# A change to a kernel

A Trainium2 kernel in raw Bass. Each change is traced through the code before it is run; then its result is given, and at the end why.

## The inputs

From the reference program:

~~~python
D_MODEL = 1024
BATCH = 1
SEQ = 256
DEPTH = 2
N_META = 16
CHUNK = 128
RET_HEADS = 8
RET_DK = D_MODEL // (2 * RET_HEADS)
RET_DV = 2 * RET_DK
SB_HEADS = 8
SB_DH = D_MODEL // (2 * SB_HEADS)
D_FF = ((8 * D_MODEL // 3 + 255) // 256) * 256
ROPE_BASE = 10000.0
EPS = 1e-6
COL_SIZES = [RET_HEADS * RET_DK, RET_HEADS * RET_DK, RET_HEADS * RET_DV, RET_HEADS * RET_DV,
             SB_HEADS * SB_DH, SB_HEADS * SB_DH, SB_HEADS * SB_DH, D_MODEL, D_MODEL]
D_IN = int(sum(COL_SIZES))
SPLITS = [int(s) for s in np.cumsum(COL_SIZES)[:-1]]
kernel_name = "hybrid_retention_stickbreaking_macaron"
_drawn_inputs = setup_inputs
def setup_inputs(seed: int = 0) -> dict:
    key = jax.random.key(seed)
    ks = jax.random.split(key, 20)
    f32 = jnp.float32
    def w(k, shape, fan_in):
        return jax.random.normal(k, shape, f32) * fan_in ** -0.5
    def gain(k, shape):
        return 1.0 + 0.01 * jax.random.normal(k, shape, f32)
    return {
        "x": jax.random.normal(ks[0], (BATCH, SEQ, D_MODEL), f32),
        "meta": jax.random.normal(ks[1], (N_META, D_MODEL), f32),
        "ffn1_norm": gain(ks[2], (DEPTH, D_MODEL)),
        "ffn1_w_gu": w(ks[3], (DEPTH, D_MODEL, 2 * D_FF), D_MODEL),
        "ffn1_w_down": w(ks[4], (DEPTH, D_FF, D_MODEL), D_FF),
        "mix_norm": gain(ks[5], (DEPTH, D_MODEL)),
        "w_in": w(ks[6], (DEPTH, D_MODEL, D_IN), D_MODEL),
        "ret_gn": gain(ks[7], (DEPTH, RET_HEADS * RET_DV)),
        "w_ret_proj": w(ks[8], (DEPTH, RET_HEADS * RET_DV, D_MODEL), RET_HEADS * RET_DV),
        "w_sb_proj": w(ks[9], (DEPTH, SB_HEADS * SB_DH, D_MODEL), SB_HEADS * SB_DH),
        "w_out": w(ks[10], (DEPTH, D_MODEL, D_MODEL), D_MODEL),
        "ffn2_norm": gain(ks[11], (DEPTH, D_MODEL)),
        "ffn2_w_gu": w(ks[12], (DEPTH, D_MODEL, 2 * D_FF), D_MODEL),
        "ffn2_w_down": w(ks[13], (DEPTH, D_FF, D_MODEL), D_FF),
        "final_norm": gain(ks[14], (D_MODEL,)),
    }
def setup_inputs(seed=0):
    import zlib
    import numpy as np
    out = dict(_drawn_inputs(seed))
    spreads = {}
    factors = {'ffn1_norm': 7.91, 'mix_norm': 5.114, 'ret_gn': 8.0, 'ffn2_norm': 8.0, 'final_norm': 5.756}
    for name, (base, spread) in spreads.items():
        noise = np.random.default_rng([zlib.crc32(name.encode()), seed]).standard_normal(out[name].shape)
        drawn = base * np.exp(spread * noise) if base else spread * noise
        out[name] = __import__('jax').numpy.asarray(drawn.astype(out[name].dtype))
    for name, factor in factors.items():
        out[name] = (out[name] * factor).astype(out[name].dtype)
    return out
~~~

## The kernel

This version passes the check below. Parts that the changes do not touch are left out, as marked.

~~~python
from contextlib import ExitStack
import concourse.bass as bass
import numpy as np
from concourse import mybir
F32 = mybir.dt.float32
F32R = mybir.dt.float32r
ALU = mybir.AluOpType
ACT = mybir.ActivationFunctionType
P = 128
D = 1024
DEPTH = 2
N_META = 16
SEQ = 256
T = N_META + SEQ
HEADS = 8
DK = 64
DV = 128
D_FF = 2816
EPS = 1e-6
DC = D // P
FC = D_FF // P
ITERS = FC // 2
BLOCKS = 8
# ... lines 24 to 39 stand in the diff
S_Y = 2 * U_Y
S_OUT = S_Y + len(Y_STEPS)
MIX = S_OUT + 8
OUT_BANKS = [6, 4, 0, 2]
OUT_AFTER = [None, 5, 6, 7]
PER_LAYER = 2 * FFN + MIX
UNITS = U_Y - U_V + len(Y_UNITS)
# ... lines 47 to 56 stand in the diff
            return ctx.enter_context(nc.sbuf_tensor(name, shape, dt))
        def sem(name):
            return ctx.enter_context(nc.semaphore(name))
        raw = sb("raw", [P, RING, PIECE])
        w_hi = sb("w_hi", [P, RING, PIECE], F32R)
        w_lo = sb("w_lo", [P, RING, PIECE], F32R)
        h = sb("h", [P, DC, T])
        xh = sb("xh", [P, DC, T], F32R)
        xl = sb("xl", [P, DC, T], F32R)
        gh = sb("gh", [P, FC, T], F32R)
# ... lines 67 to 80 stand in the diff
        gain = sb("gain", [P, 3 * DEPTH + 1, DC])
        gn_gain = sb("gn_gain", [P, DEPTH, HEADS])
        eps = sb("eps", [P, 1])
        scl = sb("scl", [P, 2, T])
        act = sb("act", [P, 2, T])
# ... lines 86 to 88 left out
        ssq = sb("ssq", [P, 2, T])
        ms = sb("ms", [P, T])
        r = sb("r", [P, T])
        dec = sb("dec", [P, SCORES])
        ro = sb("ro", [P, T])
        rs, rr = gv[:, 0, :], gv[:, 1, :]
        rs_hi, rs_lo = gh[:, MERGE_C, :], gl[:, MERGE_C, :]
        r_cos, r_sin = scl[:, 0, :], scl[:, 1, :]
        rn = xg[:, 1, 0, :]
        sa = ssq[:, :, :].rearrange("p a t -> p (a t)")[:, 0:SCORES]
# ... lines 99 to 108 stand in the diff
        def twice(ap, q0):
            return ap[:, q0:T].unsqueeze(1).to_broadcast([P, 2, T - q0])
        def pair(n, q0):
            return bank[:, n:n + 2, q0:T]
        def first_query(l):
            return N_META if isinstance(l, int) and l == DEPTH - 1 else 0
        def pair_of(keys, c):
# ... lines 116 to 121 stand in the diff
            return l * UNITS + (u - U_V + 1)
        def layers(eng, layer):
            with eng.Fori(0, DEPTH - 1) as l:
                layer(l)
            layer(DEPTH - 1)
        raw_ready = [sem(f"raw_ready{i}") for i in range(RING)]
        hi_ready, lo_ready, piece_done = sem("hi_ready"), sem("lo_ready"), sem("piece_done")
        gains_in, gn_gains_in, table_in, squares_in = sem("gains_in"), sem("gn_gains_in"), sem("table_in"), sem("squares_in")
        h_loaded = [sem(f"h_loaded{p}") for p in range(PAIRS)]
        pads_ready, masks_ready, out_stored = sem("pads_ready"), sem("masks_ready"), sem("out_stored")
        scaled_out, out_ready, last_out = sem("scaled_out"), sem("out_ready"), sem("last_out")
        h_new, x_scaled, xh_ready, x_ready = sem("h_new"), sem("x_scaled"), sem("xh_ready"), sem("x_ready")
        sq_ready, ssq_added, ssum_done = sem("sq_ready"), sem("ssq_added"), sem("ssum_done")
        ms_ready, rms_ready, r_ready = sem("ms_ready"), sem("rms_ready"), sem("r_ready")
        gate_scaled, gate_act, up_gated = sem("gate_scaled"), sem("gate_act"), sem("up_gated")
        g_val, gh_ready, g_ready = sem("g_val"), sem("gh_ready"), sem("g_ready")
        unit_evicted, swapped, rot_cos, rot_sin, rotated = sem("unit_evicted"), sem("swapped"), sem("rot_cos"), sem("rot_sin"), sem("rotated")
        r_rotary, v_summed = sem("r_rotary"), sem("v_summed")
        v_turned, v_ready, rg_ready, sig_ready = sem("v_turned"), sem("v_ready"), sem("rg_ready"), sem("sig_ready")
        ret_scores, ret_decayed, ret_o, ro_ready = sem("ret_scores"), sem("ret_decayed"), sem("ret_o"), sem("ro_ready")
        rs_ready, rs_split, ret_var = sem("rs_ready"), sem("rs_split"), sem("ret_var")
        ln_ready, rr_ready, rn_ready, gated, rh_ready, ret_ready = (sem("ln_ready"), sem("rr_ready"), sem("rn_ready"),
                                                                  sem("gated"), sem("rh_ready"), sem("ret_ready"))
# ... lines 145 to 150 stand in the diff
        def _(sp_):
            def load(j, n):
                sp_.dma_start(raw[:, j, :], stream[n]).then_inc(raw_ready[j], 16)
            def load_h(p):
                sp_.dma_start(h[:, 2 * p:2 * p + 2, :], h_in[:, 2 * p:2 * p + 2, :]).then_inc(h_loaded[p], 16)
            load(0, 0)
            load_h(1)
            load(1, 1)
            load_h(3)
# ... lines 160 to 166 stand in the diff
            sp_.dma_start(table[:, :], tables).then_inc(table_in, 16)
            sp_.dma_start(gn_gain[:, :, :], gn_gains).then_inc(gn_gains_in, 16)
            with sp_.Fori(2, DEPTH * PER_LAYER // RING) as i:
                for j in range(RING):
                    sp_.wait_ge(lo_ready, i * RING + (j - RING + 1))
                    load(j, i * RING + j)
            for p in (0, 1, 3, 2):
                if p < PAIRS - 1:
                    sp_.wait_ge(out_ready, p + 1)
                else:
                    sp_.wait_ge(last_out, 1)
                sp_.dma_start(h_out[:, 2 * p:2 * p + 2, :], h[:, 2 * p:2 * p + 2, N_META:T]).then_inc(out_stored, 16)
            sp_.wait_ge(out_stored, 16 * PAIRS)
        @block.gpsimd
# ... lines 181 to 198 stand in the diff
            pool.wait_ge(scaled_out, DC)
            pool.tensor_tensor(h[:, DC - 2:DC, N_META:T], h[:, DC - 2:DC, N_META:T], twice(r, N_META),
                               ALU.mult).then_inc(last_out, 1)
        @block.scalar
        def _(eng):
# ... lines 204 to 254 left out
            def mixer(l):
                base = l * PER_LAYER + FFN
                qf = first_query(l)
                for s in range(MIX):
# ... lines 259 to 266 left out
                    if s % 2 and u < U_V:
# ... lines 268 to 270 left out
                        for q in range(4):
                            a, b = 32 * q, 32 * (q ^ 1)
                            eng.activation(act[b:b + 32, :, q0:T], bank[a:a + 32, 2 * (u % 2):2 * (u % 2) + 2, q0:T],
                                           ACT.Copy).then_inc(swapped, 1)
                    k = s // 2 - 1 - U_SV
                    if s % 2 == 0 and 0 <= k < 2:
                        eng.wait_ge(v_turned, l * 6 + (4 + k + 1))
                        eng.activation(sv[:, 0:2, 256 * k:256 * k + 256],
                                       bank[:, 6, :].rearrange("p (i f) -> p i f", i=2), ACT.Copy).then_inc(v_ready, 1)
                        eng.activation(sv[0:TOK[2][1], 2, 256 * k:256 * k + 256],
                                       bank[0:TOK[2][1], 7, 0:256], ACT.Copy).then_inc(v_ready, 1)
                    if s % 2 and U_G <= u < U_SK:
# ... lines 283 to 297 stand in the diff
                    hd = (s - RET0 - 2) // 2
                    if (s - RET0) % 2 == 0 and 0 <= hd < HEADS:
                        eng.wait_ge(ret_var, l * HEADS + (hd + 1))
                        eng.activation(rr[:, qf:T], bank[:, 5, qf:T], ACT.Ln, bias=eps[:, 0:1]).then_inc(ln_ready, 1)
                        eng.wait_ge(ln_ready, l * HEADS + (hd + 1))
                        eng.activation(rr[:, qf:T], rr[:, qf:T], ACT.Exp, scale=-0.5).then_inc(rr_ready, 1)
                    hd = (s - SB0) // 2
                    if (s - SB0) % 2 == 0 and 0 <= hd < HEADS:
                        eng.wait_ge(z_done, l * HEADS + (hd + 1))
                        eng.activation(sa[:, qf:], bank[:, 6, qf:SCORES], ACT.Abs).then_inc(sa_step, 1)
                        eng.wait_ge(sa_step, l * 3 * HEADS + (3 * hd + 1))
                        eng.activation(sa[:, qf:], sa[:, qf:], ACT.Exp, scale=-1.0).then_inc(sa_step, 1)
                        eng.wait_ge(sa_step, l * 3 * HEADS + (3 * hd + 2))
# ... lines 311 to 317 stand in the diff
                    hd = (s - SB0 - 1) // 2
                    if (s - SB0) % 2 == 1 and 0 <= hd < HEADS:
                        eng.wait_ge(cum_done, l * HEADS + (hd + 1))
                        eng.activation(pa[:, qf:], bank[:, 6, qf:SCORES], ACT.Exp).then_inc(pa_ready, 1)
                    k = s - (SB0 + 2 * HEADS)
                    if 0 <= k < PAIRS:
                        for gate, unit in ((ga, U_GA[k]), (gb, U_GB + k)):
                            eng.wait_ge(unit_evicted, evicted(l, unit))
# ... lines 326 to 334 left out
            def layer(l):
                ffn(l, 0)
                mixer(l)
                ffn(l, 1)
# ... lines 339 to 352 left out
        def _(eng):
# ... lines 354 to 421 left out
            def mixer(l):
# ... lines 423 to 426 left out
                for s in range(MIX):
# ... lines 428 to 449 left out
                    if (s - RET0) % 2 == 1 and 0 <= hd < HEADS:
# ... lines 451 to 455 left out
                        eng.wait_ge(rg_ready, l * PAIRS + (hd // 2 + 1))
                        eng.scalar_tensor_tensor(rn[:, qf:T], rn[:, qf:T], gn_gain[:, bass.ds(l, 1), hd], rg[:, hd, qf:T],
                                                 ALU.mult, ALU.mult).then_inc(gated, 1)
                    hd = (s - RET0 - 4) // 2
                    if (s - RET0) % 2 == 0 and 0 <= hd < HEADS:
                        eng.wait_ge(rh_ready, l * HEADS + (hd + 1))
                        eng.tensor_tensor(gl[:, RET_C + hd, qf:T], rn[:, qf:T], gh[:, RET_C + hd, qf:T].bitcast(F32),
                                          ALU.subtract).then_inc(ret_ready, 1)
                    hd = (s - RET0 - 2) // 2
# ... lines 465 to 473 stand in the diff
                        eng.wait_ge(sp_made, l * 2 * HEADS + 2 * (hd + 1))
                        eng.tensor_tensor(sp_lo[:, qf:], sp[:, qf:], sp_hi[:, qf:].bitcast(F32), ALU.subtract).then_inc(sp_ready, 1)
                    hd = (s - SB0 - 4) // 2
                    if (s - SB0) % 2 == 0 and 0 <= hd < HEADS:
                        eng.wait_ge(sbh_ready, l * HEADS + (hd + 1))
                        c, f0 = SB_C + hd // 2, DK * (hd % 2)
                        eng.tensor_tensor(gl[f0:f0 + DK, c, qf:T], bank[f0:f0 + DK, 7, qf:T],
                                          gh[f0:f0 + DK, c, qf:T].bitcast(F32), ALU.subtract).then_inc(sb_ready, 1)
# ... lines 482 to 496 left out
                    if s % 2 and u < U_Y:
                        q0 = first_kept(u, qf)
                        res, rb = pair(2 * (u % 2), q0), twice(r, q0)
# ... lines 500 to 504 left out
                        elif u < U_SK or U_SV <= u < U_SV + 2:
                            if u == U_V:
                                eng.wait_ge(rot_sin, l * U_V + U_V)
                            if U_V < u <= U_G:
                                eng.wait_ge(v_turned, l * 6 + (u - U_V))
                            if U_G < u < U_SK:
                                eng.wait_ge(rg_ready, l * PAIRS + (u - U_G))
                            if u == U_SV:
                                eng.wait_ge(rg_ready, l * PAIRS + PAIRS)
                            if u == U_SV + 1:
# ... lines 515 to 525 stand in the diff
                        else:
                            dst, k = (ga, U_GA.index(u)) if u < U_GB else (gb, u - U_GB)
                            c = 2 * k
                            eng.tensor_tensor(dst[:, c:c + 2, q0:T], res, rb, ALU.mult).then_inc(unit_evicted, 1)
                    if S_Y <= s < S_OUT and Y_STEPS[s - S_Y][1] == "s":
                        j, _, k, _ = Y_STEPS[s - S_Y]
                        c = 2 * k
                        eng.wait_ge(sig_ready, l * 2 * PAIRS + (2 * k + 2))
                        eng.tensor_tensor(gb[:, c:c + 2, qf:T], pair(Y_BANKS[j % 3], qf), gb[:, c:c + 2, qf:T],
                                          ALU.mult).then_inc(unit_evicted, 1)
                        eng.wait_ge(unit_evicted, evicted(l, U_Y + j))
                        eng.tensor_tensor(ga[:, c:c + 2, qf:T], ga[:, c:c + 2, qf:T], gb[:, c:c + 2, qf:T],
                                          ALU.add).then_inc(y_merged, 1)
                        if s == S_OUT - 1:
                            merged_lo(k)
# ... lines 541 to 546 stand in the diff
                    if s % 2 == 0 and 0 <= k < 4:
                        n = TOK[2][1]
                        turned = bank[:, 4, :].rearrange("p (i m f) -> p i m f", i=2, m=2)
                        turned2 = bank[0:n, 5, 0:2 * P].rearrange("p (m f) -> p m f", m=2)
                        eng.wait_ge(v_turned, l * 6 + (k + 1))
                        if k:
                            eng.wait_ge(v_ready, l * 12 + 2 * k)
                        eng.tensor_reduce(vsum[:, 0:2, :], turned, mybir.AxisListType.X, ALU.add).then_inc(v_summed, 1)
                        eng.tensor_reduce(vsum[0:n, 2, :], turned2, mybir.AxisListType.X, ALU.add).then_inc(v_summed, 1)
                        eng.wait_ge(v_summed, l * 8 + 2 * (k + 1))
                        eng.scalar_tensor_tensor(rv[:, 0:2, 256 * k:256 * k + 256].rearrange("p i (m f) -> p i m f", m=2),
                                                 vsum[:, 0:2, :].unsqueeze(3).to_broadcast([P, 2, 2, P]), -1.0 / DV, turned,
                                                 ALU.mult, ALU.add).then_inc(v_ready, 1)
                        eng.scalar_tensor_tensor(rv[0:n, 2, 256 * k:256 * k + 256].rearrange("p (m f) -> p m f", m=2),
                                                 vsum[0:n, 2, :].unsqueeze(2).to_broadcast([n, 2, P]), -1.0 / DV, turned2,
# ... lines 562 to 573 stand in the diff
                ffn(l, 1)
            eng.memset(gv[:, :, :], 0.0).then_inc(g_ready, 1)
            eng.wait_ge(gains_in, 16)
            for p in range(PAIRS):
                eng.wait_ge(h_loaded[p], 16)
                scale_h(0, p, 0)
                if p == 0:
                    split_lo(0, 0)
                lo_of_h(0, p, 0)
                if p == 1:
                    split_lo(1, 1)
            split_lo(2, 2)
# ... lines 586 to 592 stand in the diff
            eng.wait_ge(scaled_out, DC)
            for p in range(PAIRS - 1):
                eng.tensor_tensor(h[:, 2 * p:2 * p + 2, N_META:T], h[:, 2 * p:2 * p + 2, N_META:T], twice(r, N_META),
                                  ALU.mult).then_inc(out_ready, 1)
        @block.tensor
        def _(pe):
            def use(n, slot, blocks, before=None):
                pe.wait_ge(lo_ready, n + 1)
                for b, (hi, lo, out, first, last) in enumerate(blocks):
# ... lines 602 to 607 left out
                    mm = pe.matmul(out, wl, hi, start=False, stop=last)
# ... lines 609 to 612 left out
            def sum_of_squares(rnd, q0, final=False):
# ... lines 614 to 616 left out
                mm = pe.matmul(bank[:, 4, q0:T], ones, ssq[:, 1, q0:T], start=False, stop=not final)
                if final:
                    pe.wait_ge(sq_ready, rnd * PAIRS + PAIRS)
                    pe.matmul(bank[:, 4, q0:T], ones, sqh[:, 0, q0:T], start=False, stop=False)
                    mm = pe.matmul(bank[:, 4, q0:T], ones, sqh[:, 1, q0:T], start=False, stop=True)
# ... lines 622 to 662 left out
            def turn_values(b):
                for m in range(2):
                    for j, (t0, n) in enumerate(TOK):
                        out = bank[0:n, b, 256 * j + P * m:256 * j + P * m + P] if j < 2 else bank[0:n, b + 1, P * m:P * m + P]
                        mm = pe.transpose(out, scl[:, m, t0:t0 + n], ident)
                mm.then_inc(v_turned, 1)
            def mixer(l):
                base = l * PER_LAYER + FFN
                rnd = l * 3 + 1
                qf = first_query(l)
                def piece(s, blocks, before=None):
# ... lines 674 to 688 stand in the diff
                    before = {}
                    if s == 2:
                        before[0] = lambda: sum_of_squares(rnd, 0)
                    hd = (s - SB0 - 2) // 2
                    if (s - SB0) % 2 == 0 and 0 <= hd < HEADS:
                        before[3] = lambda hd=hd: subtract_sums(hd)
                    if s < S_Y:
                        if s % 2 == 0 and 2 <= u < U_V + 2:
                            pe.wait_ge(rot_cos, l * U_V + (u - 1))
# ... lines 698 to 723 left out
                    for u0, cnt, first, b in ((U_V, 4, 0, 4), (U_SV, 2, 4, 6)):
                        k = s // 2 - 1 - u0
                        if s % 2 == 0 and 0 <= k < cnt:
                            if s == 2 * U_V + 2:
                                pe.wait_ge(squares_in, 32)
                            pe.wait_ge(unit_evicted, evicted(l, u0 + k))
# ... lines 730 to 745 stand in the diff
                        pe.wait_ge(rs_split, l * HEADS + (hd + 1))
                        pe.matmul(bank[:, 5, qf:T], ones_r, rs_hi[:, qf:T], start=True, stop=False)
                        pe.matmul(bank[:, 5, qf:T], ones_r, rs_lo[:, qf:T], start=False, stop=True).then_inc(ret_var, 1)
# ... lines 749 to 759 stand in the diff
                                           qz[:, hd // 2, hd % 2, q:T], start=(i == 0), stop=True, skip_group_check=True)
                        mm.then_inc(ret_scores, 1)
                    hd = (s - SB0 - 3) // 2
                    if (s - SB0) % 2 == 1 and 0 <= hd < HEADS:
# ... lines 764 to 791 stand in the diff
                ffn(l, 1)
            layers(pe, layer)
            sum_of_squares(3 * DEPTH, N_META, True)
def piece_stream(a):
    pieces = []
    def k_halves(w, c0, cols, halves=2):
        for half in range(halves):
            part = w[half * 4 * P:(half + 1) * 4 * P, c0:c0 + cols]
            pieces.append(part.reshape(4, P, cols).transpose(1, 0, 2).reshape(P, PIECE))
    def ffn(gu, down):
# ... lines 802 to 804 left out
        for q in range(QUADS):
            for c in range(ITERS - 2):
                part = down[c * 2 * P:(c + 1) * 2 * P, q * 4 * P:(q + 1) * 4 * P]
                pieces.append(part.reshape(2, P, 4, P).transpose(1, 2, 0, 3).reshape(P, PIECE))
            for half in range(2):
                part = down[(FC - 4) * P:, (q * 4 + half * 2) * P:(q * 4 + half * 2 + 2) * P]
# ... lines 811 to 824 left out
def constants():
    f = np.float32
    row = np.arange(P)
    freq = f(10000.0) ** (-np.arange(0, DK, 2, dtype=f) / f(DK))
    angle = (np.arange(T, dtype=f)[None, :] * freq[row % 32][:, None]).astype(f)
    sign = np.where(row % DK < DK // 2, -1.0, 1.0)[:, None]
# ... lines 831 to 842 stand in the diff
    from concourse.bass_utils import run_bass_kernel_spmd
    a = {k: np.asarray(v) for k, v in inputs.items()}
    tokens = np.concatenate([a["meta"], a["x"][0]], axis=0)
    norms = [n for l in range(DEPTH) for n in (a["ffn1_norm"][l], a["mix_norm"][l], a["ffn2_norm"][l])]
# ... lines 847 to 861 left out
~~~

## The check

Each version is built for the chip and then run in the instruction-level simulator with its race detector on. The run must end, and the outputs must be finite and agree with the reference within bounds. A version can fail by a data race, a semaphore race, a deadlock, NaN or inf, wrong values, a read of memory that it has not written, or a refusal by the build. The simulator fills memory that was never written with NaN and refuses most reads of bytes that still belong to an earlier tile.

## Change 1, to the kernel above

~~~diff
--- before.py
+++ after.py
@@ -24,16 +24,17 @@
 PIECE = BLOCKS * P
 RING = 4
 TOK = [(0, P), (P, P), (2 * P, T - 2 * P)]
-SEG = [0, T, T + (T - P)]
-SCORES = T + (T - P) + (T - 2 * P)
-KEYS = 4 * T + 3 * P - T
+TAIL, TAIL0 = T - 2 * P, 2 * P
+TILES = TOK[:2]
+SEG = [0, T]
+SCORES = T + (T - P)
 GU = 4 * ITERS
 QUADS = 2
 FFN = GU + QUADS * ITERS
 U_Q, U_K, U_V, U_G, U_SK, U_SV, U_GB, U_Y = 0, 2, 4, 8, 12, 14, 22, 26
-U_SQ = [16, 19]
-U_GA = [17, 18, 20, 21]
-W_IN_UNITS = [*range(12), 14, 15, 16, 17, 12, 18, 19, 13, *range(20, 26)]
+U_SQ = [16, 17]
+U_GA = [18, 19, 20, 21]
+W_IN_UNITS = [*range(12), 14, 15, 16, 17, 12, 13, *range(18, 26)]
 Y_UNITS = [("r", 0), ("r", 1), ("r", 2), ("s", 0), ("s", 1), ("s", 2), ("r", 3), ("s", 3)]
 Y_STEPS = [(j, kind, pr, half) for j, (kind, pr) in enumerate(Y_UNITS) for half in range(2 if kind == "r" else 1)]
 Y_BANKS = [0, 2, 4]
@@ -47,10 +48,12 @@
 PAIRS = DC // 2
 ADDS = PAIRS - 1
 RET0, SB0 = 24, 37
+RET_TAIL, SB_TAIL = 20, 36
 NEG = -2.0 ** 100
 C_COS, C_SIN, C_DECAY = 0, T, 2 * T
-C_ONES, C_IDENT, C_NEG, C_CUM, C_ALL = (P * i for i in range(5))
-SQUARES = 5 * P
+C_TAIL = C_DECAY + HEADS * T
+C_ONES, C_IDENT, C_NEG, C_CUM, C_ALL, C_NEG_TAIL, C_CUM_TAIL, C_LAST = (P * i for i in range(8))
+SQUARES = 8 * P
 def trunk(nc, stream, h_in, gains, gn_gains, tables, squares, h_out):
     with ExitStack() as ctx:
         def sb(name, shape, dt=F32):
@@ -67,14 +70,22 @@
         gl = sb("gl", [P, FC, T], F32R)
         RET_C, SB_C, MERGE_C = 0, 8, 12
         qz = sb("qz", [P, 4, 2, T])
-        rk = sb("rk", [P, KEYS])
+        rk = sb("rk", [P, 4 * T])
         rv = sb("rv", [P, 3, D])
         rg = sb("rg", [P, DC, T])
-        sk = sb("sk", [P, KEYS])
+        sk = sb("sk", [P, 4 * T])
+        sq1 = sb("sq1", [P, 2, T])
+        sqz_tail = sb("sqz_tail", [P, 2, 2, TAIL])
+        rv_tail = sb("rv_tail", [P, P])
+        sv_tail = sb("sv_tail", [P, P])
+        weight_tail = sb("weight_tail", [P, P])
+        sums_tail = sb("sums_tail", [P, P])
+        ro_tail = sb("ro_tail", [P, P])
+        so_tail = sb("so_tail", [P, P])
         sv = sb("sv", [P, 3, D // 2])
         ga = rg
         gb = rv[:, :, :].rearrange("p a b -> p (a b)")[:, 0:DC * T].rearrange("p (c t) -> p c t", t=T)
-        table = sb("table", [P, C_DECAY + HEADS * SCORES])
+        table = sb("table", [P, C_TAIL + P])
         square = sb("square", [P, C_NEG])
         square_r = sb("square_r", [P, SQUARES], F32R)
         vsum = sb("vsum", [P, 3, 2])
@@ -99,10 +110,15 @@
         sp = sqh[:, :, :].rearrange("p a t -> p (a t)")[:, 0:SCORES]
         sp_hi, sp_lo = (g[:, FC - 2:FC, :].rearrange("p a t -> p (a t)")[:, 0:SCORES] for g in (gh, gl))
         pa = xg[:, 0, :, :].rearrange("p a t -> p (a t)")[:, 0:SCORES]
+        key_tail = ssq[:, :, :].rearrange("p a t -> p (a t)")[:, 0:4 * P]
+        sa_tail, sp_tail = ms[:, 0:P], ms[:, P:2 * P]
+        sp_tail_hi, sp_tail_lo = (g[:, MERGE_C + 1, 0:P] for g in (gh, gl))
+        staged = rv[:, :, :].rearrange("p a b -> p (a b)")[:, 0:SQUARES - C_NEG]
         bank = ctx.enter_context(nc.psum_tensor("bank", [P, 8, 512], F32))
         cos, sin = table[:, C_COS:C_COS + T], table[:, C_SIN:C_SIN + T]
         ones, ident = (square[:, c:c + P] for c in (C_ONES, C_IDENT))
         ones_r, ident_r, neg_r, cum_r, allneg_r = (square_r[:, c:c + P] for c in (C_ONES, C_IDENT, C_NEG, C_CUM, C_ALL))
+        neg_tail_r, cum_tail_r, last_r = (square_r[:, c:c + P] for c in (C_NEG_TAIL, C_CUM_TAIL, C_LAST))
         bank67 = bank[:, 6:8, :].rearrange("p b c -> p (b c)")
         def strided_pair(c, step, n):
             return bank67[:, c:c + 2 * step].rearrange("p (i q) -> p i q", i=2)[:, :, 0:n]
@@ -116,6 +132,8 @@
             return keys[:, c * T:(c + 2) * T].rearrange("p (c t) -> p c t", t=T)
         def key_tile(keys, hd, t0):
             return keys[:, hd // 2 * T + t0:hd // 2 * T + t0 + P]
+        def tail_keys(keys):
+            return keys[:, :].rearrange("p (c t) -> p c t", t=T)[:, :, TAIL0:T].unsqueeze(2).to_broadcast([P, 4, HEADS, TAIL])
         def first_kept(u, qf):
             return 0 if U_K <= u < U_G or U_SK <= u < U_SV + 2 else qf
         def evicted(l, u):
@@ -145,6 +163,16 @@
         z_done, sa_step, sp_made, sp_ready = sem("z_done"), sem("sa_step"), sem("sp_made"), sem("sp_ready")
         cum_done, pa_ready = sem("cum_done"), sem("pa_ready")
         sbo_done, sbh_ready, sb_ready = sem("sbo_done"), sem("sbh_ready"), sem("sb_ready")
+        ret_tail_scores, ret_tail_decayed, ret_tail_o, ro_tail_ready = (sem("ret_tail_scores"), sem("ret_tail_decayed"),
+                                                                        sem("ret_tail_o"), sem("ro_tail_ready"))
+        z_tail_done, sa_tail_step, sp_tail_made, sp_tail_ready = (sem("z_tail_done"), sem("sa_tail_step"),
+                                                                  sem("sp_tail_made"), sem("sp_tail_ready"))
+        cum_tail_done, pa_tail_ready, sbo_tail_done, so_tail_ready = (sem("cum_tail_done"), sem("pa_tail_ready"),
+                                                                      sem("sbo_tail_done"), sem("so_tail_ready"))
+        key_tail_ready = sem("key_tail_ready")
+        rv_tail_in, sv_tail_in, sums_tail_ready = sem("rv_tail_in"), sem("sv_tail_in"), sem("sums_tail_ready")
+        ret_o_joined, sbo_joined, sa_joined, sq1_placed = (sem("ret_o_joined"), sem("sbo_joined"), sem("sa_joined"),
+                                                           sem("sq1_placed"))
         y_merged, yh_ready, y_ready = sem("y_merged"), sem("yh_ready"), sem("y_ready")
         block = ctx.enter_context(nc.Block())
         @block.sync
@@ -160,7 +188,7 @@
             load(2, 2)
             load(3, 3)
             sp_.dma_start(square[:, :], squares[:, 0:C_NEG]).then_inc(squares_in, 16)
-            sp_.dma_start(dec[:, 0:SQUARES - C_NEG], squares[:, C_NEG:SQUARES]).then_inc(squares_in, 16)
+            sp_.dma_start(staged, squares[:, C_NEG:SQUARES]).then_inc(squares_in, 16)
             for j in range(RING):
                 sp_.wait_ge(lo_ready, j + 1)
                 load(j, RING + j)
@@ -181,18 +209,34 @@
         def _(pool):
             pool.memset(eps[:, :], EPS).then_inc(pads_ready, 1)
             pool.memset(qz[:, :, :, :], 0.0).then_inc(pads_ready, 1)
-            pool.memset(rk[:, 4 * T:KEYS], 0.0).then_inc(pads_ready, 1)
-            pool.memset(sk[:, 4 * T:KEYS], 0.0).then_inc(pads_ready, 1)
-            pool.memset(rv[:, 2, :], 0.0).then_inc(pads_ready, 1)
-            pool.memset(sv[:, 2, :], 0.0).then_inc(pads_ready, 1)
+            pool.memset(sqz_tail[:, :, :, :], 0.0).then_inc(pads_ready, 1)
+            pool.memset(sv_tail[:, :], 0.0).then_inc(pads_ready, 1)
             def add_squares(rnd, p):
                 pool.wait_ge(sq_ready, rnd * PAIRS + (p + 1))
                 if p > 1:
                     pool.wait_ge(ssq_added, rnd * ADDS + (p - 1))
                 pool.tensor_tensor(ssq[:, :, :], ssq[:, :, :], sqh[:, :, :], ALU.add).then_inc(ssq_added, 1)
-            with pool.Fori(0, 3 * DEPTH) as rnd:
-                for p in range(1, PAIRS):
-                    add_squares(rnd, p)
+            def layer(l):
+                for i in range(3):
+                    if i == 2:
+                        place_queries(l)
+                    for p in range(1, PAIRS):
+                        add_squares(l * 3 + i, p)
+            def place_keys(keys):
+                pool.tensor_copy(key_tail.rearrange("p (c h t) -> p c h t", c=4, h=HEADS), tail_keys(keys)).then_inc(key_tail_ready, 1)
+            def place_queries(l):
+                qf = first_query(l)
+                pool.wait_ge(ssum_done, l * 3 + 2)
+                pool.wait_ge(rotated, l * U_V + U_V)
+                place_keys(rk)
+                pool.wait_ge(ret_tail_scores, l + 1)
+                pool.wait_ge(unit_evicted, evicted(l, U_SK + 1))
+                place_keys(sk)
+                pool.wait_ge(unit_evicted, evicted(l, U_SQ[1]))
+                pool.wait_ge(ret_scores, l * HEADS + HEADS)
+                for i, f0 in enumerate((0, DK)):
+                    pool.tensor_copy(qz[f0:f0 + DK, 2:4, i, qf:T], sq1[f0:f0 + DK, :, qf:T]).then_inc(sq1_placed, 1)
+            layers(pool, layer)
             for p in range(1, PAIRS - 1):
                 add_squares(3 * DEPTH, p)
             pool.wait_ge(r_ready, 3 * DEPTH + 1)
@@ -283,15 +327,42 @@
                         eng.wait_ge(unit_evicted, evicted(l, u))
                         c = 2 * (u - U_G)
                         eng.activation(rg[:, c:c + 2, qf:T], scl[:, :, qf:T], ACT.Silu).then_inc(rg_ready, 1)
+                    if s == RET_TAIL:
+                        eng.wait_ge(v_ready, l * 12 + 8)
+                        for hd in range(HEADS):
+                            eng.dma_start(rv_tail[TAIL * hd:TAIL * hd + TAIL, :],
+                                          rv[0:TAIL, 2, hd * DV:(hd + 1) * DV]).then_inc(rv_tail_in, 16)
+                    if s == RET_TAIL + 2:
+                        eng.wait_ge(ret_tail_o, l + 1)
+                        eng.activation(ro_tail[:, :], bank[:, 5, P:2 * P], ACT.Copy).then_inc(ro_tail_ready, 1)
                     if s == RET0:
                         eng.preload_act_table_set("natural_log_exp_and_others")
+                    if s == SB_TAIL - 2:
+                        eng.wait_ge(v_ready, l * 12 + 12)
+                        for hd in range(HEADS):
+                            f0 = DK * (hd % 2)
+                            eng.dma_start(sv_tail[TAIL * hd:TAIL * hd + TAIL, f0:f0 + DK],
+                                          sv[0:TAIL, 2, hd * DK:(hd + 1) * DK]).then_inc(sv_tail_in, 16)
+                    if s == SB_TAIL:
+                        eng.wait_ge(z_tail_done, l + 1)
+                        eng.activation(sa_tail, bank[:, 7, 0:P], ACT.Abs).then_inc(sa_tail_step, 1)
+                        eng.wait_ge(sa_tail_step, 3 * l + 1)
+                        eng.activation(sa_tail, sa_tail, ACT.Exp, scale=-1.0).then_inc(sa_tail_step, 1)
+                        eng.wait_ge(sa_tail_step, 3 * l + 2)
+                        eng.activation(sa_tail, sa_tail, ACT.Ln, bias=1.0).then_inc(sa_tail_step, 1)
+                    if s == SB_TAIL + 2:
+                        eng.wait_ge(sums_tail_ready, l + 1)
+                        eng.activation(weight_tail[:, :], bank[:, 7, 0:P], ACT.Exp).then_inc(pa_tail_ready, 1)
+                    if s == SB_TAIL + 3:
+                        eng.wait_ge(sbo_tail_done, l + 1)
+                        eng.activation(so_tail[:, :], bank[:, 7, 2 * P:3 * P], ACT.Copy).then_inc(so_tail_ready, 1)
                     hd = (s - RET0 - 3) // 2
                     if (s - RET0) % 2 == 1 and 0 <= hd < HEADS:
                         eng.wait_ge(gated, l * HEADS + (hd + 1))
                         eng.activation(gh[:, RET_C + hd, qf:T], rn[:, qf:T], ACT.Copy).then_inc(rh_ready, 1)
                     hd = (s - RET0 - 1) // 2
                     if (s - RET0) % 2 == 1 and 0 <= hd < HEADS:
-                        eng.wait_ge(ret_o, l * HEADS + (hd + 1))
+                        eng.wait_ge(ret_o_joined, l * HEADS + (hd + 1))
                         eng.activation(ro[:, qf:T], bank[:, 5, qf:T], ACT.Copy).then_inc(ro_ready, 1)
                         eng.activation(rs[:, qf:T], bank[:, 5, qf:T], ACT.Square).then_inc(rs_ready, 1)
                         eng.activation(rs_hi[:, qf:T], bank[:, 5, qf:T], ACT.Square).then_inc(rs_ready, 1)
@@ -311,7 +382,7 @@
                         eng.activation(sa[:, qf:], sa[:, qf:], ACT.Ln, bias=1.0).then_inc(sa_step, 1)
                     hd = (s - SB0 - 3) // 2
                     if (s - SB0) % 2 == 1 and 0 <= hd < HEADS:
-                        eng.wait_ge(sbo_done, l * HEADS + (hd + 1))
+                        eng.wait_ge(sbo_joined, l * HEADS + (hd + 1))
                         f0 = DK * (hd % 2)
                         eng.activation(gh[f0:f0 + DK, SB_C + hd // 2, qf:T], bank[f0:f0 + DK, 7, qf:T],
                                        ACT.Copy).then_inc(sbh_ready, 1)
@@ -465,9 +536,22 @@
                     if (s - RET0) % 2 == 0 and 0 <= hd < HEADS:
                         eng.wait_ge(rs_ready, l * 2 * HEADS + 2 * (hd + 1))
                         eng.tensor_tensor(rs_lo[:, qf:T], rs[:, qf:T], rs_hi[:, qf:T].bitcast(F32), ALU.subtract).then_inc(rs_split, 1)
+                    if s == SB_TAIL + 1:
+                        eng.wait_ge(sa_tail_step, 3 * l + 3)
+                        for whole_or_hi in (sp_tail, sp_tail_hi):
+                            eng.scalar_tensor_tensor(whole_or_hi, bank[:, 7, 0:P], 0.0, sa_tail, ALU.max, ALU.add).then_inc(sp_tail_made, 1)
+                        eng.wait_ge(sp_tail_made, 2 * l + 2)
+                        eng.tensor_tensor(sp_tail_lo, sp_tail, sp_tail_hi.bitcast(F32), ALU.subtract).then_inc(sp_tail_ready, 1)
+                    if s == SB_TAIL + 2:
+                        eng.wait_ge(cum_tail_done, l + 1)
+                        eng.tensor_copy(sums_tail[3 * P // 4:P, :], bank[3 * P // 4:P, 7, P:2 * P]).then_inc(sums_tail_ready, 1)
+                        eng.wait_ge(sums_tail_ready, l + 1)
                     hd = (s - SB0 - 1) // 2
                     if (s - SB0) % 2 == 1 and 0 <= hd < HEADS:
                         eng.wait_ge(sa_step, l * 3 * HEADS + 3 * (hd + 1))
+                        eng.tensor_tensor(sa[3 * P // 4:P, SCORES - TAIL:], sa[3 * P // 4:P, SCORES - TAIL:],
+                                          sums_tail[3 * P // 4:P, TAIL * hd:TAIL * hd + TAIL], ALU.add).then_inc(sa_joined, 1)
+                        eng.wait_ge(sa_joined, l * HEADS + (hd + 1))
                         for whole_or_hi in (sp, sp_hi):
                             eng.scalar_tensor_tensor(whole_or_hi[:, qf:], bank[:, 6, qf:SCORES], 0.0, sa[:, qf:],
                                                      ALU.max, ALU.add).then_inc(sp_made, 1)
@@ -515,11 +599,20 @@
                                 eng.wait_ge(v_turned, l * 6 + 5)
                             eng.tensor_tensor(scl[:, :, q0:T], res, rb, ALU.mult).then_inc(unit_evicted, 1)
                         elif u in U_SQ:
-                            k = U_SQ.index(u)
-                            eng.wait_ge(ret_scores, l * HEADS + 4 * (k + 1))
-                            for i, f0 in enumerate((0, DK)):
-                                mm = eng.scalar_tensor_tensor(qz[f0:f0 + DK, 2 * k:2 * k + 2, i, q0:T], res[f0:f0 + DK], DK ** -0.5,
-                                                              rb[f0:f0 + DK], ALU.mult, ALU.mult)
+                            def scaled_queries(dst, rows, cols):
+                                n = cols.stop - cols.start
+                                return eng.scalar_tensor_tensor(dst, bank[rows, 2 * (u % 2):2 * (u % 2) + 2, cols], DK ** -0.5,
+                                                                r[rows, cols].unsqueeze(1).to_broadcast([rows.stop - rows.start, 2, n]),
+                                                                ALU.mult, ALU.mult)
+                            if u == U_SQ[0]:
+                                eng.wait_ge(ret_scores, l * HEADS + 4)
+                                for i, f0 in enumerate((0, DK)):
+                                    mm = scaled_queries(qz[f0:f0 + DK, 0:2, i, q0:T], slice(f0, f0 + DK), slice(q0, T))
+                            else:
+                                eng.wait_ge(pads_ready, 4)
+                                for i, f0 in enumerate((0, DK)):
+                                    scaled_queries(sqz_tail[f0:f0 + DK, :, i, :], slice(f0, f0 + DK), slice(TAIL0, T))
+                                mm = scaled_queries(sq1[:, :, q0:T], slice(0, P), slice(q0, T))
                             mm.then_inc(unit_evicted, 1)
                         elif u < U_SV:
                             eng.tensor_tensor(pair_of(sk, 2 * (u - U_SK)), res, rb, ALU.mult).then_inc(unit_evicted, 1)
@@ -541,6 +634,21 @@
                     if s >= S_OUT and s % 2:
                         p = (s - S_OUT) // 2
                         update_h(l * 3 + 2, p, OUT_BANKS[p], 1.0, qf)
+                    hd = (s - RET0 - 1) // 2
+                    if (s - RET0) % 2 == 1 and 0 <= hd < HEADS:
+                        if hd == 0:
+                            eng.wait_ge(ro_tail_ready, l + 1)
+                        eng.wait_ge(ret_o, l * HEADS + (hd + 1))
+                        eng.tensor_tensor(bank[:, 5, TAIL0:T], bank[:, 5, TAIL0:T], ro_tail[:, TAIL * hd:TAIL * hd + TAIL],
+                                          ALU.add).then_inc(ret_o_joined, 1)
+                    hd = (s - SB0 - 3) // 2
+                    if (s - SB0) % 2 == 1 and 0 <= hd < HEADS:
+                        if hd == 0:
+                            eng.wait_ge(so_tail_ready, l + 1)
+                        eng.wait_ge(sbo_done, l * HEADS + (hd + 1))
+                        f0 = DK * (hd % 2)
+                        eng.tensor_tensor(bank[f0:f0 + DK, 7, TAIL0:T], bank[f0:f0 + DK, 7, TAIL0:T],
+                                          so_tail[f0:f0 + DK, TAIL * hd:TAIL * hd + TAIL], ALU.add).then_inc(sbo_joined, 1)
                     for n in [] if s == MIX - 2 else [s - 1, s] if s == MIX - 1 else [s]:
                         split_lo(base + (n + RING), (FFN + n) % RING)
                     k = s // 2 - 1 - U_V
@@ -562,12 +670,16 @@
                                                  ALU.mult, ALU.add).then_inc(v_ready, 1)
                     hd = (s - RET0) // 2
                     if (s - RET0) % 2 == 0 and 0 <= hd < HEADS:
-                        c = C_DECAY + hd * SCORES
+                        c = C_DECAY + hd * T
                         if hd:
                             eng.wait_ge(ret_o, l * HEADS + hd)
                         eng.wait_ge(ret_scores, l * HEADS + (hd + 1))
-                        eng.tensor_tensor(dec[:, qf:], bank[:, 4, qf:SCORES], table[:, c + qf:c + SCORES],
-                                          ALU.mult).then_inc(ret_decayed, 1)
+                        eng.tensor_tensor(dec[:, qf:T], bank[:, 4, qf:T], table[:, c + qf:c + T], ALU.mult).then_inc(ret_decayed, 1)
+                        eng.tensor_tensor(dec[:, T:SCORES], bank[:, 4, T:SCORES], table[:, c:c + T - P], ALU.mult).then_inc(ret_decayed, 1)
+                    if s == RET_TAIL:
+                        eng.wait_ge(ret_tail_scores, l + 1)
+                        eng.tensor_tensor(weight_tail[:, :], bank[:, 5, 0:P], table[:, C_TAIL:C_TAIL + P],
+                                          ALU.mult).then_inc(ret_tail_decayed, 1)
             def layer(l):
                 ffn(l, 0)
                 mixer(l)
@@ -586,7 +698,7 @@
             split_lo(3, 3)
             eng.wait_ge(squares_in, 32)
             eng.tensor_copy(square_r[:, 0:C_NEG], square[:, :]).then_inc(masks_ready, 1)
-            eng.tensor_copy(square_r[:, C_NEG:], dec[:, 0:SQUARES - C_NEG]).then_inc(masks_ready, 1)
+            eng.tensor_copy(square_r[:, C_NEG:], staged).then_inc(masks_ready, 1)
             layers(eng, layer)
             norm_factor(3 * DEPTH, N_META)
             eng.wait_ge(r_ready, 3 * DEPTH + 1)
@@ -674,15 +786,15 @@
                     use(base + s, (FFN + s) % RING, blocks, before)
                 def subtract_sums(hd):
                     pe.wait_ge(sp_ready, l * HEADS + (hd + 1))
-                    n = TOK[2][1]
                     for part in (sp_hi, sp_lo):
-                        def add_sum(out, weights, summed):
-                            return pe.matmul(out, weights, summed, start=False, stop=True, skip_group_check=True)
-                        add_sum(bank[:, 6, qf:SCORES], cum_r, part[:, qf:])
-                        add_sum(bank[:, 6, P:SEG[1]], allneg_r, part[:, SEG[1]:SEG[2]])
-                        mm = add_sum(strided_pair(SEG[1] - n, T - P, n), allneg_r,
-                                     part[:, SEG[2]:SCORES].unsqueeze(1).to_broadcast([P, 2, n]))
+                        pe.matmul(bank[:, 6, qf:SCORES], cum_r, part[:, qf:], start=False, stop=True, skip_group_check=True)
+                        mm = pe.matmul(bank[:, 6, P:T], allneg_r, part[:, T:SCORES], start=False, stop=True, skip_group_check=True)
                     mm.then_inc(cum_done, 1)
+                def tail_scores(b, queries):
+                    for c in range(4):
+                        mm = pe.matmul(bank[:, b, 2 * TAIL * c:2 * TAIL * (c + 1)].rearrange("p (i q) -> p i q", i=2),
+                                       key_tail[:, P * c:P * (c + 1)], queries(c), start=(c == 0), stop=True, skip_group_check=True)
+                    return mm
                 first_unit(rnd, lambda half, before: piece(half, k_half(xh, xl, half, 0, qf), before), 0, 0)
                 for s in range(2, MIX):
                     u = s // 2
@@ -730,16 +842,27 @@
                             if k:
                                 pe.wait_ge(v_ready, l * 12 + 2 * (first + k))
                             turn_values(b)
+                    if s == RET_TAIL:
+                        pe.wait_ge(pads_ready, 4)
+                        pe.wait_ge(key_tail_ready, 2 * l + 1)
+                        pe.wait_ge(v_ready, l * 12 + 8)
+                        tail_scores(5, lambda c: qz[:, c, :, TAIL0:T]).then_inc(ret_tail_scores, 1)
+                    if s == RET_TAIL + 2:
+                        pe.wait_ge(ret_tail_decayed, l + 1)
+                        pe.wait_ge(rv_tail_in, (l + 1) * HEADS * 16)
+                        pe.matmul(bank[:, 5, P:2 * P], rv_tail[:, :], weight_tail[:, :], start=True, stop=True).then_inc(ret_tail_o, 1)
                     hd = (s - RET0 - 1) // 2
                     if (s - RET0) % 2 == 1 and 0 <= hd < HEADS:
-                        pe.wait_ge(ret_decayed, l * HEADS + (hd + 1))
+                        pe.wait_ge(ret_decayed, l * 2 * HEADS + 2 * (hd + 1))
                         if hd:
                             pe.wait_ge(ln_ready, l * HEADS + hd)
-                        for i, (t0, cnt) in enumerate(TOK):
+                        else:
+                            pe.wait_ge(ro_tail_ready, l + 1)
+                        for i, (t0, _) in enumerate(TILES):
                             q = max(t0, qf)
                             c = SEG[i] + q - t0
                             mm = pe.matmul(bank[:, 5, q:T], rv[:, i, hd * DV:(hd + 1) * DV],
-                                           dec[:, c:c + T - q], start=(i == 0), stop=(i == 2))
+                                           dec[:, c:c + T - q], start=(i == 0), stop=(i == 1))
                         mm.then_inc(ret_o, 1)
                     hd = (s - RET0 - 2) // 2
                     if (s - RET0) % 2 == 0 and 0 <= hd < HEADS:
@@ -749,11 +872,8 @@
                     hd = (s - RET0) // 2
                     if (s - RET0) % 2 == 0 and 0 <= hd < HEADS:
                         if hd == 0:
-                            pe.wait_ge(pads_ready, 6)
                             pe.wait_ge(masks_ready, 2)
-                            pe.wait_ge(rotated, l * U_V + U_V)
-                            pe.wait_ge(v_ready, l * 12 + 8)
-                        for i, (t0, cnt) in enumerate(TOK):
+                        for i, (t0, _) in enumerate(TILES):
                             q = max(t0, qf)
                             c = SEG[i] + q - t0
                             mm = pe.matmul(bank[:, 4, c:c + T - q], key_tile(rk, hd, t0),
@@ -764,28 +884,46 @@
                         pe.wait_ge(pa_ready, l * HEADS + (hd + 1))
                         if hd:
                             pe.wait_ge(sb_ready, l * HEADS + hd)
-                        for i, (t0, cnt) in enumerate(TOK):
+                        else:
+                            pe.wait_ge(so_tail_ready, l + 1)
+                        for i, (t0, _) in enumerate(TILES):
                             q = max(t0, qf)
                             c = SEG[i] + q - t0
                             mm = pe.matmul(bank[:, 7, q:T], sv[:, i, hd // 2 * P:(hd // 2 + 1) * P],
-                                           pa[:, c:c + T - q], start=(i == 0), stop=(i == 2))
+                                           pa[:, c:c + T - q], start=(i == 0), stop=(i == 1))
                         mm.then_inc(sbo_done, 1)
                     hd = (s - SB0) // 2
                     if (s - SB0) % 2 == 0 and 0 <= hd < HEADS:
-                        if hd == 0:
-                            pe.wait_ge(v_ready, l * 12 + 12)
-                        else:
+                        if hd:
                             pe.wait_ge(pa_ready, l * HEADS + hd)
-                        for i, (t0, cnt) in enumerate(TOK):
+                        if hd == 4:
+                            pe.wait_ge(sq1_placed, 2 * l + 2)
+                        for i, (t0, _) in enumerate(TILES):
                             q = max(t0, qf)
                             c = SEG[i] + q - t0
                             pe.matmul(bank[:, 6, c:c + T - q], key_tile(sk, hd, t0),
                                       qz[:, hd // 2, hd % 2, q:T], start=(i == 0), stop=True, skip_group_check=True)
                         pe.matmul(strided_pair(0, T, P), ident_r[:, :],
                                   neg_r[:, :].unsqueeze(1).to_broadcast([P, 2, P]),
-                                  start=False, stop=True, skip_group_check=True)
-                        pe.matmul(bank[:, 6, SEG[2]:SCORES], ident_r[:, :], neg_r[:, 0:TOK[2][1]],
                                   start=False, stop=True, skip_group_check=True).then_inc(z_done, 1)
+                    if s == SB_TAIL:
+                        pe.wait_ge(unit_evicted, evicted(l, U_SQ[1]))
+                        pe.wait_ge(key_tail_ready, 2 * l + 2)
+                        pe.wait_ge(v_ready, l * 12 + 12)
+                        tail_scores(7, lambda c: qz[:, c, :, TAIL0:T] if c < 2 else sqz_tail[:, c - 2, :, :])
+                        pe.matmul(bank[:, 7, 0:P], ident_r[:, :], neg_tail_r, start=False, stop=True,
+                                  skip_group_check=True).then_inc(z_tail_done, 1)
+                    if s == SB_TAIL + 1:
+                        pe.wait_ge(sp_tail_ready, l + 1)
+                        for part in (sp_tail_hi, sp_tail_lo):
+                            pe.matmul(bank[:, 7, 0:P], cum_tail_r, part, start=False, stop=True, skip_group_check=True)
+                            mm = pe.matmul(bank[:, 7, P:2 * P], last_r, part, start=False, stop=True, skip_group_check=True)
+                        mm.then_inc(cum_tail_done, 1)
+                    if s == SB_TAIL + 3:
+                        pe.wait_ge(pa_tail_ready, l + 1)
+                        pe.wait_ge(sums_tail_ready, l + 1)
+                        pe.wait_ge(sv_tail_in, (l + 1) * HEADS * 16)
+                        pe.matmul(bank[:, 7, 2 * P:3 * P], sv_tail[:, :], weight_tail[:, :], start=True, stop=True).then_inc(sbo_tail_done, 1)
             def layer(l):
                 ffn(l, 0)
                 mixer(l)
@@ -831,12 +969,16 @@
     tables = [np.cos(angle), sign * np.sin(angle)]
     for hd in range(HEADS):
         log_gamma = np.log(1.0 - 2.0 ** (-5.0 - hd))
-        for t0, _ in TOK:
-            diff = np.arange(T - t0)[None, :] - row[:, None]
-            tables.append(np.where(diff >= 0, np.exp(log_gamma * np.maximum(diff, 0)), 0.0) * DK ** -0.5)
+        diff = np.arange(T)[None, :] - row[:, None]
+        tables.append(np.where(diff >= 0, np.exp(log_gamma * np.maximum(diff, 0)), 0.0) * DK ** -0.5)
     key, query = row[:, None], row[None, :]
+    same_head = key // TAIL == query // TAIL
+    log_gammas = np.log(1.0 - 2.0 ** (-5.0 - row // TAIL))[:, None]
+    tables.append(np.where(same_head & (key <= query), np.exp(log_gammas * np.maximum(query - key, 0)), 0.0) * DK ** -0.5)
     squares = [np.full((P, P), 1.0 / P), np.eye(P), np.where(key >= query, NEG, 0.0),
-               np.where(key >= query, -1.0, 0.0), np.full((P, P), -1.0)]
+               np.where(key >= query, -1.0, 0.0), np.full((P, P), -1.0),
+               np.where(same_head & (key < query), 0.0, NEG), np.where(same_head & (key >= query), -1.0, 0.0),
+               np.where(query == P - 1, 1.0, 0.0) + np.zeros((P, P))]
     return [np.ascontiguousarray(np.concatenate(x, axis=1), dtype=f) for x in (tables, squares)]
 def kernel(**inputs):
     import concourse.bacc as bacc
~~~

### Trace

1. The diff, in order:
   - Constants: SCORES 432→416, TILES of two, TAIL=16, TAIL0=256, U_SQ=[16,17], U_GA=[18..21], W_IN_UNITS, C_TAIL, SQUARES=1024.
   - Buffers: rk and sk shrink to 1088; sq1, sqz_tail, six [P,P] tail tiles; key_tail over ssq, sa_tail/sp_tail over ms, sp_tail_hi/lo over chunk 13 of gh/gl, staged over rv.
   - New semaphores; sync stages masks into rv; Pool has four memsets, key and query placement.
   - ACT: tail DMAs, copies, Abs/Exp/Ln. DVE: tail softplus, sums, joins in banks 5 and 7, query eviction, split decay. PE: tail matmuls in banks 5 and 7, two-tile loops.
   - Host tables follow.

2. Space. Growth is 2176+256+3072+1536−896−2432−64 = 3648 bytes. Printed tiles: ring 49152, h/xh/xl 26112, gh/gl 47872, qz 8704, rk/sk 8704, rv 12288, rg 8704, sq1, sqz_tail and tails 5504, sv 6144, table 11392, square and square_r 5120, small tiles 316, scl/act 4352, ssq/ms/r 4352, dec 1664, ro 1088: 201468. Lines 86-88 are left out; the views suggest gv, xg and sqh at about 8704, giving 210172 against about 212992. That fits, narrowly, if they hold only these.

3. Weight order. Index 16 takes unit 12, index 17 takes 13, and 18..25 take themselves. U_SQ, U_GA and U_GB name exactly those, and the 26 entries remain a permutation. ga aliases rg: GA unit 18 evicts at s=37 into chunks 0,1, long after heads 0,1 were gated (s=27, 29). Unit 21 evicts at s=43, while head 7 is gated at s=41. No live chunk is overwritten.

4. Staging. C_NEG=256 and SQUARES=1024, so staged is 768 wide, matching six host blocks. DVE waits `squares_in, 32`, the full count of both DMAs, before copying. The Pool memset of rv is gone; DVE's first rv writes follow its own copy. Row padding of rv chunk 2 has no reader, since only rv[0:16,2] is fetched.

5. key_tail in ssq. Does it meet the square sums? Pool first waits `ssum_done, l*3+2`, which follows the mix round. Copy 1 (rk) follows `rotated`. PE reads at s=20 after key_tail_ready 2l+1. Copy 2 (sk) follows ret_tail_scores l+1 and evicted unit 13. PE reads at s=36. ACT next writes sa at s=37, after already waiting z_tail_done at s=36. Round l*3+2 is added after place_queries in Pool order. The 4×8×16 copy equals 512 columns. PE's dropped `rotated` wait is inherited through Pool's copy, and `v_ready` 8 moved to s=20.

6. Retention tail. Chunk c writes bank 5 columns 32c+16i+q, i.e. 16*head+q. start only at c=0 clears the bank bits, so later disjoint columns overwrite, as the Trainium skill's PSUM page states. Decay masks unequal heads and key>query. The eight rv_tail DMAs fill all 128 rows; PE waits 128(l+1), the full total, which avoids the DMA page's partial-count trap. Output goes to bank 5 columns 128:256; ACT copies it, and head 0 waits `ro_tail_ready` before start=True there.

7. Retention join. Main tiles: seg 0 covers 272 queries, seg 1 covers 144 at column 272. The table slice `c:c+T-P` gives the same relative distance. ret_decayed is two per head and PE waits 16l+2(hd+1). DVE adds 16 columns at 256:272, then ACT waits ret_o_joined, so bank 5 is not touched by both. For head 0 DVE waits ret_o 1, head 4 waits 5, head 7 waits 8. The join is placed before split_lo in the step, so an ACT wait on it cannot hold hi_ready back from the join.

8. Queries. Unit 16 at s=33 needs ret_scores 4, reached at s=30. Unit 17 at s=35 writes sqz_tail after pads_ready 4 and sq1; its third instruction increments. Pool writes qz[:,2:4] after ret_scores 8 (s=38), while SB head 4 at s=45 waits sq1_placed 2l+2. The tail at s=36 reads qz for c<2 and sqz_tail for c=2,3, so it does not need Pool's placement. Zero halves stay zero.

9. Stick-breaking tail. Masked scores of −2^100 yield softplus 0 and exp 0. cum_tail sums keys at or after m in the same head. last_r puts the total over all rows into row 127; rows 96..126 are zero. Bank 7 columns 128:256 have bits cleared by the c=0 start, so hi overwrites and lo adds. Adding the total at sa row 127, columns 400:416, is key 255 with queries 256..271; cum_r subtracts it from every tile-1 key and allneg from tile 0. That reproduces the removed third tile.

10. Bank 7 order. ACT Abs, then DVE after sa_tail_step 3, then PE after sp_tail_ready, DVE copy after cum_tail_done, ACT Exp after sums_tail_ready, PE at s=39 after both, ACT copy after sbo_tail_done, and head 0 at s=40 after so_tail_ready. Every pair is chained. Join, ACT copy and the low-part subtraction are chained by sbo_joined and sbh_ready.

11. Does the chain close on itself? PE s=36 needs unit 17 (DVE 35) and Pool's second copy, neither of which needs ACT 36. ACT 36 then runs, with Ln for head 5 after it. PE 37 issues ret_o and z, then waits sp_tail_ready, which DVE 37 gives before its join. DVE 38 needs only cum_tail_done and sa_step 3. PE 39 needs pa_ready 1 and pa_tail_ready, both from ACT 38. No cycle.

12. Reuse across layers. sv_tail's memset reaches ACT through pads_ready 4, PE and ret_tail_o before s=34. weight_tail's DVE write in layer 1 follows so_tail_ready of layer 0; ACT's rewrite follows ret_tail_o. rv_tail, sv_tail, ro_tail and so_tail are rewritten by ACT only after waits implying their readers finished. ms and chunk 13 are idle between norm and merge as far as printed. Left-out lines could hold another pads_ready count; none is shown.

13. No fault was found. The riskiest access is key_tail inside ssq, closed by `pool.wait_ge(ssum_done, l * 3 + 2)` and ACT's `eng.wait_ge(z_tail_done, l + 1)`. Remaining doubt lies in the narrow space total and hidden lines. The forecast is a pass.

Verdict before the run: it passes the check (chance of passing: 80 in 100).

### Result

The version passed the check. It also gave the right result on a Trainium2 chip.

## Why change 1 passed

A near version failed with a data race:

~~~text
PsumBankConflict: PSUM bank conflict (core 0): Activation READ(bank) and the earlier DVE READ(bank) both use PSUM bank 7, partitions 96-127, and nothing orders them: the earlier instruction is DVE instruction #288 and engine Activation is only synchronized with DVE instructions through #284.
Prior Instruction I-2258 : DVE TensorCopy wait:S[cum_tail_done]>=1 out=[dt.float32@sums_tail_set+12288:[[128, 32], [1, 128]]] in=[dt.float32@bank_set+396928:[[4096, 32], [1, 128]]]  update:S[sums_tail_ready]++1
[cut]
~~~

From that version to this one:

~~~diff
--- before.py
+++ after.py
@@ -352,5 +352,5 @@
                         eng.activation(sa_tail, sa_tail, ACT.Ln, bias=1.0).then_inc(sa_tail_step, 1)
                     if s == SB_TAIL + 2:
-                        eng.wait_ge(cum_tail_done, l + 1)
+                        eng.wait_ge(sums_tail_ready, l + 1)
                         eng.activation(weight_tail[:, :], bank[:, 7, 0:P], ACT.Exp).then_inc(pa_tail_ready, 1)
                     if s == SB_TAIL + 3:
@@ -916,7 +916,7 @@
                     if s == SB_TAIL + 1:
                         pe.wait_ge(sp_tail_ready, l + 1)
-                        for i, part in enumerate((sp_tail_hi, sp_tail_lo)):
+                        for part in (sp_tail_hi, sp_tail_lo):
                             pe.matmul(bank[:, 7, 0:P], cum_tail_r, part, start=False, stop=True, skip_group_check=True)
-                            mm = pe.matmul(bank[:, 7, P:2 * P], last_r, part, start=(i == 0), stop=True, skip_group_check=True)
+                            mm = pe.matmul(bank[:, 7, P:2 * P], last_r, part, start=False, stop=True, skip_group_check=True)
                         mm.then_inc(cum_tail_done, 1)
                     if s == SB_TAIL + 3:
~~~

The weakest place is PSUM bank 7 in the stick-breaking tail. After `cum_tail_done`, DVE copies `bank[3 * P // 4:P, 7, P:2 * P]` into `sums_tail`, while ACT's Exp reads `bank[:, 7, 0:P]`. The columns are disjoint, but both reads cover partitions 96-127 of one bank. The deciding rule is in the PSUM skill page and the message: two engines may not touch the same bank and quadrant unordered, even when both only read.

In the near version ACT waited `cum_tail_done, l + 1`, the same increment that releases the DVE copy. The message names that TensorCopy as the earlier DVE read and an Activation READ as the other. ACT was synchronized with DVE only through #284, before #288. The Activation is not printed; the changed wait makes it likely the Exp.

Here ACT waits `sums_tail_ready, l + 1`. DVE increments it once per layer, on that very copy, so the Exp starts only after the copy completes. The next accesses are chained too. PE at s=39 waits `pa_tail_ready` and `sums_tail_ready`, ACT's copy waits `sbo_tail_done`, and head 0's `start=True` matmul waits `so_tail_ready`. DVE's join then waits `sbo_done`, and ACT's read waits `sbo_joined`.

The trace in hindsight. Step 10 decided it: "DVE copy after cum_tail_done, ACT Exp after sums_tail_ready" is the order the near version lacked, though step 13 named `key_tail` as the riskiest access.

Step 2, "−2432": the table goes from 4000 to 2848 columns, which is −4608 bytes, so growth is 1472, not 3648. Its 201468 total holds.

Step 11, "DVE 38 needs only cum_tail_done and sa_step 3": in layer 0 it also waits `rs_ready` 14, `rh_ready` 6, `ret_o` 7 and `ret_scores` 8.

Steps 2, 5 and 12 leaned on left-out lines. The pass settles the doubts about space and about a further pads_ready count.

To carry over. When an added tail step lets two engines read different columns of one PSUM bank after the same PE semaphore, check that one reader waits on the other's completion wherever their partition quadrants overlap.
